# A change to a kernel

A Trainium2 kernel in raw Bass. Each change is traced through the code before it is run; then its result is given, and at the end why.

## The inputs

From the reference program:

~~~python
D_MODEL = 1024
BATCH = 1
SEQ = 256
DEPTH = 4
DEC_BATCH = 1
DEC_SEQ = 32
PAST_LEN = 128
CHUNK = 64
Q_BLOCK = 128
N_MIXERS = 3
N_A = (DEPTH + 2) // 3
N_B = (DEPTH + 1) // 3
N_C = DEPTH // 3
EPS = 1e-6
A_PROJ = 2
A_INNER = A_PROJ * D_MODEL
A_HEADS = 4
A_DH = A_INNER // A_HEADS
A_CONV = 4
B_HEADS = 16
B_DH = D_MODEL // B_HEADS
SB_SCALE = B_DH ** -0.5
C_HEADS = 16
C_Q_RANK = 384
C_KV_RANK = 256
C_NOPE = 64
C_ROPE = 32
C_VDIM = 64
C_SCALE = (C_NOPE + C_ROPE) ** -0.5
ROPE_THETA = 10000.0
D_FF = 4 * D_MODEL
kernel_name = 'hybrid_mlstm_stickbreak_mla_stream_step'
~~~

The reference program's inputs, by name, type and shape:

~~~text
x_prompt: float32 [1, 256, 1024]
x_sample: float32 [1, 32, 1024]
state_mlstm_C: float32 [2, 1, 4, 512, 512]
state_mlstm_n: float32 [2, 1, 4, 512]
state_mlstm_m: float32 [2, 1, 4]
state_mlstm_conv: float32 [2, 1, 3, 2048]
cache_sb_k: float32 [1, 1, 128, 16, 64]
cache_sb_v: float32 [1, 1, 128, 16, 64]
cache_mla_ckv: float32 [1, 1, 128, 256]
cache_mla_krope: float32 [1, 1, 128, 32]
norm_mix: float32 [4, 1024]
norm_mlp: float32 [4, 1024]
norm_final: float32 [1024]
a_w_up: float32 [2, 1024, 4096]
a_conv_w: float32 [2, 4, 2048]
a_conv_b: float32 [2, 2048]
a_w_q: float32 [2, 4, 512, 512]
a_w_k: float32 [2, 4, 512, 512]
a_w_v: float32 [2, 4, 512, 512]
a_w_gate: float32 [2, 6144, 8]
a_b_i: float32 [2, 4]
a_b_f: float32 [2, 4]
a_g_head: float32 [2, 2048]
a_skip: float32 [2, 2048]
a_w_down: float32 [2, 2048, 1024]
b_w_qkv: float32 [1, 1024, 3072]
b_w_o: float32 [1, 1024, 1024]
c_w_dq: float32 [1, 1024, 384]
c_g_q: float32 [1, 384]
c_w_uq: float32 [1, 384, 1536]
c_w_dkv: float32 [1, 1024, 288]
c_g_kv: float32 [1, 256]
c_w_ukv: float32 [1, 256, 16, 128]
c_w_o: float32 [1, 1024, 1024]
w_ff1: float32 [4, 1024, 4096]
w_ff2: float32 [4, 4096, 1024]
~~~

## The kernel

This version passes the check below. Parts that the changes do not touch are left out, as marked.

~~~python
import concourse.bass as bass
from concourse import mybir
from contextlib import ExitStack
F32 = mybir.dt.float32
F32R = mybir.dt.float32r
ACT = mybir.ActivationFunctionType
ALU = mybir.AluOpType
AX_X = mybir.AxisListType.X
D = 1024
TP, TS = 256, 32
T = TP + TS
PAST = 128
# ... lines 13 to 16 left out
CH, CNOPE, CROPE, CV = 16, 64, 32, 64
CQD = CNOPE + CROPE
# ... lines 19 to 21 left out
P = 128
# ... lines 23 to 25 left out
TK = T + PAST
RAW = 4
SPL = 4
# ... lines 29 to 76 left out
def hybrid_trunk_kernel(nc, d, o):
    ctx = ExitStack()
    with ctx:
        place = [((nc.sbuf_base + 31) // 32) * 32]
        def at(name, shape, offset, dt=F32):
            return nc.alloc_sbuf_tensor_at(name, shape, dt, offset=offset)
# ... lines 83 to 86 left out
        BLK = 4 * T
        o_x, o_xg, o_h = take(DB * BLK), take(2 * DB * BLK), take(64 * BLK)
        o_raw, o_hi, o_lo = take(RAW * 4096), take(SPL * 2048), take(SPL * 2048)
        o_mix, o_cp = take(32 * BLK + 24576), take(4096)
# ... lines 91 to 96 left out
        RAWT = at("RAWT", [P, RAW, 1024], o_raw)
        WHI = at("WHI", [P, SPL, 512], o_hi, F32R)
        WLO = at("WLO", [P, SPL, 512], o_lo, F32R)
# ... lines 100 to 143 left out
        ob = o_h + 48 * BLK
        C0 = at("C0", [P, 2, 4, 512], ob)
        SEL = at("SEL", [4, 4, P], ob + 16384)
        BQ = at("BQ", [P, DB, T], o_mix)
        BK = at("BK", [P, DB, 384], o_mix + DB * BLK)
        BKP = at("BKP", [P, DB, PAST], o_mix + DB * BLK + 12288)
        BATT = at("BATT", [P, 3, SBW], o_mix + DB * BLK + 12288 + 4096)
        BMASK = at("BMASK", [P, SBW], o_mix + DB * BLK + 12288 + 4096 + 12 * SBW)
        BTRI = at("BTRI", [P, 2, P], o_mix + DB * BLK + 12288 + 4096 + 16 * SBW)
# ... lines 153 to 155 left out
        BVT = at("BVT", [P, 3, D], oa + DB * BLK)
        BVP = at("BVP", [P, D], oa + DB * BLK + 12288)
        ob = o_h + 40 * BLK
        BKT = at("BKT", [P, 3, D], ob)
# ... lines 160 to 167 stand in the diff
        KRT = at("KRT", [32, T], o_tmp)
        oa = o_h + 8 * BLK
        CQF = at("CQF", [P, 3, T], oa)
        CKF = at("CKF", [P, 2, T], oa + 3 * BLK)
        CKV = at("CKV", [P, 2, TK], oa + 5 * BLK)
        CSQ = at("CSQ", [P, 3, T], oa + 5 * BLK + 8 * TK)
        CV3 = at("CV3", [P, 3, 2, T], oa + 8 * BLK + 8 * TK)
        CRST = at("CRST", [P, 2, T], oa + 14 * BLK + 8 * TK)
        KROPE = at("KROPE", [32, 2, T], o_mix + 42 * BLK)
        KPERM = at("KPERM", [32, 32], o_mix + 44 * BLK)
        CPAST = at("CPAST", [P, 288], oa + 16 * BLK + 8 * TK)
        COUT = at("COUT", [P, 3, 288], oa + 17 * BLK + 8 * TK)
        assert 20 * BLK + 8 * TK <= 24 * BLK
        CSS = at("CSS", [P, 2, T], o_tmp + 2 * BLK)
        ob = o_h + 40 * BLK
        CQH = at("CQH", [P, 3, T], ob, F32R)
        CQL = at("CQL", [P, 3, T], ob + 3 * BLK, F32R)
        CKH = at("CKH", [P, 2, TK], ob + 6 * BLK, F32R)
        CKL = at("CKL", [P, 2, TK], ob + 6 * BLK + 8 * TK, F32R)
# ... lines 187 to 193 stand in the diff
        CPS = at("CPS", [P, 160], ob + 6144)
        CPTS = at("CPTS", [P, 2, 2, P], ob + 6144 + 640)
        CST_ = at("CST_", [P, 2, 4, 2], ob + 6144 + 640 + 2048)
        CSTS = at("CSTS", [P, 4], ob + 6144 + 640 + 2048 + 64)
        assert ob + 6144 + 640 + 2048 + 96 <= o_h + 64 * BLK
        YF = at("YF", [P, DB, T], o_xg)
        YO = at("YO", [P, 3, D], o_h)
        PS = ctx.enter_context(nc.psum_tensor("PS", [P, 8, 512], F32))
        def sem(name):
            return ctx.enter_context(nc.semaphore(name))
        weight_in = [sem(f"weight_in{i}") for i in range(RAW)]
        weight_hi = sem("weight_hi_ready")
        weight_lo = sem("weight_lo_ready")
        unit_done = sem("unit_done")
        group_out = sem("group_out")
        ukv_done = sem("ukv_done")
        dve_own = sem("dve_own")
        act_own = sem("act_own")
        pool_own = sem("pool_own")
        const_in, rows_in, x_in = sem("const_in"), sem("rows_in"), sem("x_in")
        xpose_done, cols_out = sem("xpose_done"), sem("cols_out")
        xg_hi, xg_lo, ssum = sem("xg_hi"), sem("xg_lo"), sem("ssum")
        stat_done, var_out, y_out = sem("stat_done"), sem("var_out"), sem("y_out")
        h_sq, h_hi, h_lo = sem("h_sq"), sem("h_hi"), sem("h_lo")
        conv_first, conv_done, xc_out, xc_hi, xc_lo, xm_hi, xm_lo, sigz_out = [
            sem(n) for n in ("conv_first", "conv_done", "xc_out", "xc_hi", "xc_lo", "xm_hi", "xm_lo", "sigz_out")]
        mconst_in, gates_done, g8_out, gsel_done, f_out, fabs_out, rows_out = [
            sem(n) for n in ("mconst_in", "gates_done", "g8_out", "gsel_done", "f_out", "fabs_out", "rows_out")]
        mask_in, sel_in = sem("mask_in"), sem("sel_in")
        acol_done, vxp_done, vxp_out = [sem(n) for n in ("acol_done", "vxp_done", "vxp_out")]
        bcast_done, score_done, darg_out, dexp_out, em_out, dmask_out, prob_out, qw_out = [
            sem(n) for n in ("bcast_done", "score_done", "darg_out", "dexp_out", "em_out", "dmask_out",
                             "prob_out", "qw_out")]
        kxp_done, kg_out, num_done, hnum_out, mean_done, hc_out, hsq_out, hvar_done = [
            sem(n) for n in ("kxp_done", "kg_out", "num_done", "hnum_out", "mean_done", "hc_out", "hsq_out",
                             "hvar_done")]
        cp_done, cp_out, cs_done, cs_out, n_done, n_out = [
            sem(n) for n in ("cp_done", "cp_out", "cs_done", "cs_out", "n_done", "n_out")]
        hv_out, hy_out, sx_out, mo_out, mh_hi, mh_lo = [
            sem(n) for n in ("hv_out", "hy_out", "sx_out", "mo_out", "mh_hi", "mh_lo")]
        c0_in = [sem(f"c0_in{i}") for i in range(2)]
        cp_dma = [sem(f"cp_dma{i}") for i in range(2)]
        cs_dma = [sem(f"cs_dma{i}") for i in range(2)]
        cvs_done, cvs_out, cvs_dma, nst_done, nst_out, nst_dma, m_out, m_dma = [
            sem(n) for n in ("cvs_done", "cvs_out", "cvs_dma", "nst_done", "nst_out", "nst_dma", "m_out", "m_dma")]
        b_in, bxp_done, bxp_out, b_dma, bpad = [sem(n) for n in ("b_in", "bxp_done", "bxp_out", "b_dma", "bpad")]
        babs_out = sem("babs_out")
# ... lines 241 to 248 stand in the diff
        cs_sc, c_max, c_exp, c_nrm, c_xp, c_pt, c_o, c_ohi, c_olo = [
            sem(n) for n in ("c_scores_done", "c_max_out", "c_exp_out", "c_norm_out", "c_xpose_done", "c_pt_out",
                             "c_o_done", "c_o_hi", "c_o_lo")]
        ss_sc, ss_max, ss_exp, ss_nrm, ss_xp, ss_pt = [
            sem(n) for n in ("s_scores_done", "s_max_out", "s_exp_out", "s_norm_out", "s_xpose_done", "s_pt_out")]
# ... lines 254 to 259 stand in the diff
        @block.sync
        def _(sp):
            def dma(out, in_, s):
                sp.dma_start(out, in_).then_inc(s, 16)
            def slot_free(n):
                if n >= RAW:
                    sp.wait_ge(weight_lo, TILE_END[n - RAW])
            def tile(st, t, src):
                n, (k, m) = st.n0 + t, (src.shape[0] // P, src.shape[1])
                slot_free(n)
                dst = RAWT[:, n % RAW, 0:k * m].rearrange("p (k m) -> p k m", k=k)
                dma(dst, src.rearrange("(k p) m -> p k m", p=P), weight_in[n % RAW])
            def looped(st, w, g0, g1):
                with sp.Fori(g0, g1) as g:
                    for c in range(4):
                        sp.wait_ge(weight_lo, 8 * g + (st.u0 + 2 * c - 6))
                        dma(RAWT[:, c, :].rearrange("p (k m) -> p k m", k=2),
# ... lines 277 to 285 left out
            def rows(row, slot, src):
# ... lines 287 to 303 left out
            for i in range(DEPTH):
                if i % 3 == 0:
# ... lines 306 to 310 left out
                    with sp.Fori(1, 4) as q:
                        for z in range(2):
                            for c in range(4):
                                sp.wait_ge(weight_lo, 16 * q + (st.u0 + 8 * z + 2 * c - 6))
# ... lines 315 to 317 left out
                    if la:
                        for b in range(2):
                            sp.wait_ge(cp_dma[b], 16 * 8 * la)
                        sp.wait_ge(cvs_dma, 32 * la)
# ... lines 322 to 333 left out
                    sp.wait_ge(unit_done, st.u1)
# ... lines 335 to 337 left out
                    sp.wait_ge(cvs_out, la + 1)
                    dma(o["p_conv"][la, 0].rearrange("j (b f) -> (j b) f", f=P), CVS[0:48, :], cvs_dma)
                    dma(o["s_conv"][la, 0].rearrange("j (b f) -> (j b) f", f=P), CVS[48:96, :], cvs_dma)
                    sp.wait_ge(vxp_out, 12 * (la + 1))
                    dma(MASKM[:], d["const_mask_ml"], mask_in)
                    sp.wait_ge(m_out, la + 1)
                    dma(o["p_m"][la, 0].rearrange("(h a) -> h a", a=1), SMALL[:, 6:7], m_dma)
                    dma(o["s_m"][la, 0].rearrange("(h a) -> h a", a=1), SMALL[:, 7:8], m_dma)
                    for h in range(AH):
                        U = AH * la + h
                        for b in range(4):
                            q = 4 * U + b
                            sp.wait_ge(cp_out, q + 1)
                            dma(o["p_C"][la, 0, h, b * P:(b + 1) * P, :], CPST[:, q % 2], cp_dma[q % 2])
                        sp.wait_ge(cs_out, U + 1)
                        dma(o["s_C"][la, 0, h].rearrange("(b p) e -> p b e", p=P), C0[:, h % 2], cs_dma[h % 2])
                        if h + 2 < AH:
                            sp.wait_ge(cs_dma[h % 2], 16 * (2 * la + h // 2 + 1))
                            dma(C0[:, h % 2], d["state_mlstm_C"][la, 0, h + 2].rearrange("(b p) e -> p b e", p=P),
                                c0_in[h % 2])
                    sp.wait_ge(nst_out, la + 1)
# ... lines 359 to 362 left out
                elif i % 3 == 1:
# ... lines 364 to 374 left out
                    sp.wait_ge(bxp_out, 14)
# ... lines 376 to 381 left out
                else:
# ... lines 383 to 385 left out
                    st, w = ST["dkv", i], d["c_w_dkv"][0]
                    for t in range(4):
                        tile(st, t, w[2 * t * P:2 * (t + 1) * P, :])
                    dma(CPAST[:, 0:CKR], d["cache_mla_ckv"][0, 0], c_in)
# ... lines 390 to 401 stand in the diff
                    sp.wait_ge(cxp_out, 3)
                    dma(o["p_ckv"][0, 0].rearrange("(a p) f -> p a f", p=P), COUT[:, 0:2, 0:CKR], c_dma)
                    dma(o["p_krope"][0, 0].rearrange("(a p) f -> p a f", p=P), COUT[:, 0:2, CKR:CKR + CROPE], c_dma)
                    dma(o["s_ckv"][0, 0], COUT[0:TS, 2, 0:CKR], c_dma)
# ... lines 406 to 414 left out
                for g in range(2):
                    for c in range(4):
                        tile(st, 16 * g + c, w[2 * c * P:2 * (c + 1) * P, 512 * g:512 * (g + 1)])
                    with sp.Fori(1, 4) as j:
                        for c in range(4):
                            sp.wait_ge(weight_lo, 8 * j + (st.u0 + 32 * g + 2 * c - 6))
                            dma(RAWT[:, c, :].rearrange("p (k m) -> p k m", k=2),
                                w[bass.ds(j * 1024 + c * 256, 256), 512 * g:512 * (g + 1)].rearrange(
                                    "(k p) m -> p k m", p=P), weight_in[c])
            sp.wait_ge(yo_out, 6)
            dma(o["y_prompt"][0].rearrange("(a p) f -> p a f", p=P), YO[:, 0:2], y_dma)
            dma(o["y_sample"][0], YO[0:TS, 2], y_dma)
            for s, n in ((y_dma, 32), (b_dma, 64), (c_dma, 64), (cvs_dma, 64), (nst_dma, 64), (m_dma, 64),
                         (cp_dma[0], 256), (cp_dma[1], 256), (cs_dma[0], 64), (cs_dma[1], 64)):
                sp.wait_ge(s, n)
        def stream(e, st, split, first=None, late_first=None, after=None, late=None, loop=False, at=5, more=None):
# ... lines 431 to 462 left out
        def _(act):
            own = [0]
            def link(ins):
                own[0] += 1
                ins.then_inc(act_own, 1)
                act.wait_ge(act_own, own[0])
            def split(st, j, c):
                if st.upt == 2:
                    if j is None:
                        j, c = divmod(c, 8)
                    slot, kk = c // 2, c % 2
                    if kk == 0:
                        act.wait_ge(weight_in[slot], 16 * j + (16 * (st.n0 // 4) + 16))
                    u = st.u0 + 8 * j + c
# ... lines 477 to 484 stand in the diff
                        act.wait_ge(weight_in[t % RAW], 16 * ((st.n0 + t) // RAW + 1))
                    act.wait_ge(unit_done, st.u0 + c - SPL + 1)
                    act.activation(WHI[:, (st.u0 + c) % SPL, 0:192], RAWT[:, t % RAW, 192 * k:192 * (k + 1)],
                                   ACT.Copy).then_inc(weight_hi, 1)
            def norm_hi(nu, half, g):
                act.wait_ge(group_out, g + 1)
                for b in range(4):
                    f = 4 * half + b
                    ins = act.activation(XGH[:, f, :], X[:, f, :], ACT.Copy,
# ... lines 494 to 501 left out
            def xc_half(la, x):
# ... lines 503 to 506 left out
                act.activation(XCF[:, :, 0:TP], CV_[:, :, 0:TP], ACT.Silu)
                act.activation(XCF[:, :, TP:T], CV_[:, :, 259:291], ACT.Silu).then_inc(xc_out, 1)
                act.wait_ge(xc_out, k + 1)
                act.activation(HH[:, 4 * x:4 * x + 4, :], XCF[:], ACT.Copy).then_inc(xc_hi, 1)
            def mlstm_up(i, la):
                st = ST["up", i]
                def after(g, b):
# ... lines 514 to 518 left out
                    act.wait_ge(group_out, st.g0 + g + 1)
# ... lines 520 to 533 left out
            def mlstm_qkv(i, la):
                up = ST["up", i]
                def gate(x):
                    act.wait_ge(group_out, up.g0 + 2 * x + 2)
# ... lines 538 to 541 left out
            def mlstm_mix(i, la):
                act.wait_ge(cvs_done, la + 1)
                act.activation(CVS[:], PS[0:96, 3, 0:P], ACT.Copy).then_inc(cvs_out, 1)
# ... lines 545 to 566 left out
                for h in range(AH):
# ... lines 568 to 570 left out
                    for b in range(4):
# ... lines 572 to 575 left out
                        act.activation(CPST[:, q % 2, :], PS[:, 4 + b, :], ACT.Copy).then_inc(cp_out, 1)
# ... lines 577 to 582 left out
                    act.activation(HH[:, 4 * h:4 * h + 4, :], HB[:], ACT.Copy).then_inc(mh_hi, 1)
                act.wait_ge(nst_done, la + 1)
                act.activation(NST[:], PS[0:32, 0, 0:P], ACT.Copy).then_inc(nst_out, 1)
            def sb_mix(i):
                for x in range(14):
                    act.wait_ge(bxp_done, x + 1)
                    if x < 2:
                        act.activation(BKP[:, 4 * x:4 * x + 4, :], PS[:, x % 8, :].rearrange("p (b t) -> p b t", b=4),
                                       ACT.Copy).then_inc(bxp_out, 1)
                    else:
# ... lines 593 to 595 left out
                        act.activation((BVT, BKT)[kv][0:n, tb, 512 * half:512 * (half + 1)], PS[0:n, x % 8, :],
                                       ACT.Copy).then_inc(bxp_out, 1)
                for s in range(BH + 4):
# ... lines 599 to 608 left out
                    if h >= 0 and h % 2:
                        act.wait_ge(bo_done, h + 1)
                        act.activation(HH[:, h // 2, :], PS[:, 5 + h // 2 % 2, 0:T], ACT.Copy).then_inc(bo_hi, 1)
            def mla_prep(i):
                act.wait_ge(cv_out, 1)
                link(act.activation(CV3[:, 1], CV3[:, 0], ACT.Ln))
                act.activation(CV3[:, 1], CV3[:, 1], ACT.Exp, scale=-0.5).then_inc(cy_out, 1)
                for b in range(3):
                    ins = act.activation(CQH[:, b, :], CQF[:, b, :], ACT.Copy, scale=COLS[:, GQ + b:GQ + b + 1])
                ins.then_inc(cq_hi, 1)
                act.wait_ge(ckv_out, 1)
                act.activation(CKH[:], CKV[:], ACT.Copy).then_inc(ck_hi, 1)
                act.wait_ge(kro_out, 1)
# ... lines 622 to 624 left out
                ins.then_inc(crep_out, 1)
                for tb, _, n in TBS:
                    act.wait_ge(cxp_done, tb + 1)
                    act.activation(COUT[0:n, tb, :], PS[0:n, 4 + tb, 0:288], ACT.Copy).then_inc(cxp_out, 1)
            def mla_mix(i):
                for s in range(CH + 3):
                    h = s
                    if h < CH and h % 4 == 0:
# ... lines 633 to 638 left out
                        act.activation(CPTS[0:TS, g % 2, 1, :], PS[0:TS, 7, P:2 * P], ACT.Copy).then_inc(ss_pt, 1)
# ... lines 640 to 649 left out
                    if 0 <= h < CH:
                        act.wait_ge(c_xp, h + 1)
                        act.activation(PTB[:, h % 2, :], PS[:, 2 + h % 2, 0:384], ACT.Copy).then_inc(c_pt, 1)
                    h = s - 3
                    if h >= 0 and h % 2:
                        act.wait_ge(c_o, h + 1)
                        act.activation(HH[:, h // 2, :], PS[:, 4 + h // 2 % 2, 0:T], ACT.Copy).then_inc(c_ohi, 1)
            for i in range(DEPTH):
# ... lines 658 to 679 left out
                def relu_hi(g, b):
                    act.wait_ge(group_out, g + (st.g0 + 1))
                    act.activation(TMP[:], TMP[:], ACT.Square).then_inc(h_sq, 1)
                    act.wait_ge(h_sq, g + (8 * i + 1))
                    act.activation(HH[:, bass.ds(4 * g, 4), :], TMP[:], ACT.Copy).then_inc(h_hi, 1)
# ... lines 685 to 694 left out
            for x in range(6):
# ... lines 696 to 698 left out
                act.activation(YO[0:n, tb, 512 * half:512 * (half + 1)], PS[0:n, (0, 1, 2, 3, 6, 7)[x], :], ACT.Copy) \
                   .then_inc(yo_out, 1)
        @block.vector
        def _(dve):
            own = [0]
            def link(ins):
                own[0] += 1
                ins.then_inc(dve_own, 1)
                dve.wait_ge(dve_own, own[0])
            def over4(ap, n=4):
                return ap.unsqueeze(1).to_broadcast([P, n, ap.shape[-1]])
            def split(st, j, c):
                if st.upt == 2:
                    if j is None:
# ... lines 713 to 720 stand in the diff
                    dve.wait_ge(weight_hi, st.u0 + c + 1)
                    dve.tensor_tensor(WLO[:, s, 0:192], RAWT[:, t % RAW, 192 * k:192 * (k + 1)],
                                      WHI[:, s, 0:192].bitcast(F32), ALU.subtract).then_inc(weight_lo, 1)
            def residual(st, g):
                dve.wait_ge(unit_done, st.done(g))
                dve.tensor_tensor(X[:, 4 * g:4 * g + 4, :], X[:, 4 * g:4 * g + 4, :], PS[:, 4 * g:4 * g + 4, 0:T],
                                  ALU.add).then_inc(group_out, 1)
            def norm_lo(nu, half):
                dve.wait_ge(xg_hi, 2 * nu + half + 1)
                for f in range(4 * half, 4 * half + 4):
                    ins = dve.scalar_tensor_tensor(XGL[:, f, :], X[:, f, :], COLS[:, gain(nu) + f:gain(nu) + f + 1],
                                                   XGH[:, f, :].bitcast(F32), ALU.mult, ALU.subtract)
# ... lines 733 to 744 left out
            for slot in range(5):
                n = (77, 112, 112, 64, 64)[slot]
                c0 = (0, cols_a(0), cols_a(1), cols_s(0), cols_s(1))[slot]
                link(dve.tensor_copy(COLS[:, c0:c0 + n], PS[:, slot, 0:n]))
            for half in range(2):
                dve.wait_ge(xpose_done, 2 + half)
                dve.tensor_copy(X[:, 4 * half:4 * half + 4, :], PS[:, 4 * half:4 * half + 4, 0:T]) \
                   .then_inc(group_out, 1)
                norm_lo(0, half) if half == 0 else None
            last = [lambda: None, lambda: norm_lo(0, 1)]
            def xm_half(la, x):
# ... lines 756 to 759 left out
                dve.tensor_tensor(HL[:, f, TP:T], TMPX[:, :, 262:294], HH[:, f, TP:T].bitcast(F32),
                                  ALU.subtract).then_inc(xm_lo, 1)
# ... lines 762 to 773 left out
            def xc_half(la, x):
                f = slice(4 * x, 4 * x + 4)
                dve.wait_ge(xc_hi, 4 * la + x + 1)
                dve.tensor_tensor(HL[:, f, :], XCF[:], HH[:, f, :].bitcast(F32), ALU.subtract).then_inc(xc_lo, 1)
            def mlstm_up(i, la):
                st = ST["up", i]
                def after(g, b):
# ... lines 781 to 785 left out
                    if g % 2 == 0:
# ... lines 787 to 798 left out
                        ins.then_inc(group_out, 1)
                    else:
                        dve.tensor_tensor(SIGZ[:, 4 * x:4 * x + 4, :], bank[:, :, 0:T], over4(RSTD[:]),
                                          ALU.mult).then_inc(group_out, 1)
# ... lines 803 to 812 left out
            def mlstm_qkv(i, la):
                st = ST["qkv", i]
                def after(x, b):
# ... lines 816 to 822 left out
                    ins.then_inc(group_out, 1)
                stream(dve, st, split, last[0], last[1], after)
                return lambda: after(11, 1)
            def mlstm_mix(i, la, evac_last):
# ... lines 827 to 881 left out
                for h in range(AH):
# ... lines 883 to 923 left out
                    dve.tensor_tensor(HL[:, H4, :], HB[:], HH[:, H4, :].bitcast(F32), ALU.subtract).then_inc(mh_lo, 1)
            def sb_mix(i, evac_last):
                evac_last()
                for s in range(BH + 4):
# ... lines 928 to 948 left out
                    if h >= 0 and h % 2:
                        dve.wait_ge(bo_hi, h // 2 + 1)
                        dve.tensor_tensor(HL[:, h // 2, :], PS[:, 5 + h // 2 % 2, 0:T],
                                          HH[:, h // 2, :].bitcast(F32), ALU.subtract).then_inc(bo_lo, 1)
            def sb_qkv(i):
                st = ST["bqkv", i]
                def after(x, b):
# ... lines 956 to 966 left out
                    ins.then_inc(group_out, 1)
                stream(dve, st, split, last[0], last[1], after)
                return lambda: after(5, 1)
            def mla_first(i):
                dve.wait_ge(unit_done, ST["dq", i].u1)
                rstd(2 * i)
                dve.tensor_tensor(CQF[:], PS[:, 0:3, 0:T], over4(RSTD[:], 3), ALU.mult).then_inc(group_out, 1)
            def mla_prep(i):
                dve.wait_ge(unit_done, ST["dkv", i].u1)
                for b in range(2):
                    dve.wait_ge(cp_dma[b], 16 * 8)
                dve.tensor_tensor(CKF[:], PS[:, 4:6, 0:T], over4(RSTD[:], 2), ALU.mult)
                dve.tensor_tensor(CKR_[:], PS[0:32, 6, 0:T], RSTD[0:32, :], ALU.mult).then_inc(group_out, 1)
                dve.wait_ge(cstat_done, 1)
# ... lines 981 to 987 stand in the diff
                dve.tensor_copy(CKRO[:, T:TK], PS[0:32, 2, 256:384]).then_inc(kro_out, 1)
                dve.wait_ge(cy_out, 1)
                v, y, t = (CV3[:, x].rearrange("p a t -> p (a t)") for x in range(3))
                newton(CRST[:].rearrange("p a t -> p (a t)"), v, y, t)
                dve.tensor_copy(CKV[:, :, T:TK], PS[:, 2, 0:256].rearrange("p (a t) -> p a t", a=2))
# ... lines 993 to 995 left out
                ins.then_inc(ckv_out, 1)
                dve.wait_ge(cq_hi, 1)
                for b in range(3):
                    ins = dve.scalar_tensor_tensor(CQL[:, b, :], CQF[:, b, :], COLS[:, GQ + b:GQ + b + 1],
                                                   CQH[:, b, :].bitcast(F32), ALU.mult, ALU.subtract)
                ins.then_inc(cq_lo, 1)
                dve.wait_ge(ck_hi, 1)
                dve.tensor_tensor(CKL[:], CKV[:], CKH[:].bitcast(F32), ALU.subtract).then_inc(ck_lo, 1)
# ... lines 1004 to 1026 stand in the diff
                    dve.tensor_copy(CVT[0:TS, 3, 256 * t:256 * (t + 1)], PS[0:TS, 7, 0:256]).then_inc(group_out, 1)
            def mla_mix(i):
                ukv_out(7)
                for s in range(CH + 3):
                    h = s
                    if h < CH and h % 4 == 0:
# ... lines 1033 to 1041 left out
                    if h < CH:
                        c = CST_[:, h % 2]
                        dve.wait_ge(cs_sc, h + 1)
# ... lines 1045 to 1048 left out
                    if 0 <= h < CH:
# ... lines 1050 to 1056 left out
                    if h >= 0 and h % 2:
                        dve.wait_ge(c_ohi, h // 2 + 1)
                        dve.tensor_tensor(HL[:, h // 2, :], PS[:, 4 + h // 2 % 2, 0:T],
                                          HH[:, h // 2, :].bitcast(F32), ALU.subtract).then_inc(c_olo, 1)
            for i in range(DEPTH):
# ... lines 1062 to 1096 left out
                def ff1_after(g, b):
# ... lines 1098 to 1102 left out
                    dve.scalar_tensor_tensor(TMP[:], PS[:, 4 * b:4 * b + 4, 0:T], 0.0, over4(RSTD[:]),
                                             ALU.max, ALU.mult).then_inc(group_out, 1)
                def ff1_late(g):
# ... lines 1106 to 1110 left out
                    dve.tensor_tensor(HL[:, bass.ds(4 * g, 4), :], TMP[:], HH[:, bass.ds(4 * g, 4), :].bitcast(F32),
                                      ALU.subtract).then_inc(h_lo, 1)
# ... lines 1113 to 1126 left out
        def _(pool):
            own = [0]
            def link(ins):
                own[0] += 1
                ins.then_inc(pool_own, 1)
                pool.wait_ge(pool_own, own[0])
            def squares(nu, half, g, done=None):
                pool.wait_ge(group_out, g + 1)
# ... lines 1135 to 1142 left out
            for i in range(DEPTH):
                la = i // 3
                if i % 3 == 0:
# ... lines 1146 to 1153 left out
                    for h in range(AH):
                        if h:
                            pool.wait_ge(mo_out, AH * la + h)
                        H4 = slice(4 * h, 4 * h + 4)
# ... lines 1158 to 1165 left out
                elif i % 3 == 1:
                    pool.wait_ge(group_out, ST["bqkv", i].g0 + 1)
                    pool.memset(BK[:, :, T:384], 0.0).then_inc(bpad, 1)
                    pool.wait_ge(b_in, 16 * 5)
                    for s in range(BH + 2):
# ... lines 1171 to 1175 left out
                        h = s - 2
                        if h >= 0:
                            pool.wait_ge(batt_out, h + 1)
                            pool.tensor_tensor(BATT[:, h % 3, :], BATT[:, h % 3, :], BMASK[:], ALU.mult) \
                                .then_inc(battm_out, 1)
                    res = ST["bo", i]
                else:
                    pool.wait_ge(group_out, ST["dq", i].g1)
                    link(pool.tensor_tensor(CSQ[:], CQF[:], CQF[:], ALU.mult))
                    link(pool.tensor_tensor(CSQ[:, 0, :], CSQ[:, 0, :], CSQ[:, 1, :], ALU.add))
                    link(pool.tensor_tensor(CSS[:, 0, :], CSQ[:, 0, :], CSQ[:, 2, :], ALU.add))
# ... lines 1187 to 1192 stand in the diff
                for half in range(2):
                    squares(2 * i + 2, half, ST["ff2", i].g0 + half)
        @block.tensor
        def _(pe):
            def mm(out, lhsT, rhs, start=True, stop=True, **kw):
                return pe.matmul(out, lhsT, rhs, start=start, stop=stop, **kw)
# ... lines 1199 to 1203 left out
            def unit(u, slot, b, cols, rh, rl, start, stop):
                pe.wait_ge(weight_lo, u + 1)
                for a, (c, m) in enumerate(cols):
                    out = PS[0:m, 4 * b + a, 0:rh.shape[-1]]
                    mm(out, WHI[:, slot, c:c + m], rh, start, False)
                    mm(out, WHI[:, slot, c:c + m], rl, False, False)
                    ins = mm(out, WLO[:, slot, c:c + m], rh, False, stop)
                ins.then_inc(unit_done, 1)
            FOUR = [(P * a, P) for a in range(4)]
            def banks_free(st, g):
                pe.wait_ge(group_out, g + (st.g0 - 1))
            def xg_group(st, g, b, nu=None, cols=FOUR):
                banks_free(st, g)
                for k in range(DB):
                    if nu is not None and k % 4 == 0:
                        pe.wait_ge(xg_lo, 2 * nu + k // 4 + 1)
                    unit(8 * g + (st.u0 + k), k % SPL, b, cols, XGH[:, k, :], XGL[:, k, :], k == 0, k == DB - 1)
            def stat(nu, evacuated):
                pe.wait_ge(ssum, 2 * nu + 2)
                pe.wait_ge(group_out, evacuated)
# ... lines 1224 to 1257 left out
            def mlstm_mix(i, la):
                st = ST["qkv", i]
                pe.wait_ge(group_out, st.g1)
# ... lines 1261 to 1367 left out
            def sb_mix(i):
                pe.wait_ge(group_out, ST["bqkv", i].g1)
# ... lines 1370 to 1386 left out
                for s in range(BH + 4):
                    h = s
                    if h < BH:
                        if h >= 5:
                            pe.wait_ge(bt_out, h - 4)
                        r, f = slice(64 * (h % 2), 64 * (h % 2) + 64), h // 2
                        z = PS[:, h % 5, :]
                        mm(z[:, 0:256], BK[r, f, 0:P], BQ[r, f, 0:TP], True, True, skip_group_check=True)
                        mm(z[:, 256:384], BK[r, f, P:TP], BQ[r, f, P:TP], False, True, skip_group_check=True)
                        mm(z[:, 384:416], BKP[r, f, :], BQ[r, f, TP:T], False, True, skip_group_check=True)
                        mm(z[:, 416:448], BK[r, f, TP:384], BQ[r, f, TP:T], False, True, skip_group_check=True) \
# ... lines 1398 to 1407 left out
                    if h >= 0:
# ... lines 1409 to 1411 left out
                        r, c = slice(64 * (h % 2), 64 * (h % 2) + 64), slice(64 * h, 64 * h + 64)
                        out, att = PS[r, 5 + h // 2 % 2, :], BATT[:, h % 3, :]
                        mm(out[:, 0:256], BVT[:, 0, c], att[:, 0:256], True, False)
                        mm(out[:, 128:256], BVT[:, 1, c], att[:, 256:384], False, True)
                        mm(out[:, 256:288], BVP[:, c], att[:, 384:416], True, False)
                        mm(out[:, 256:288], BVT[0:TS, 2, c], att[0:TS, 416:448], False, True).then_inc(bo_done, 1)
# ... lines 1418 to 1424 stand in the diff
                mm(PS[0:32, 3, 0:T], KPERM[:], CKR_[:])
                pe.wait_ge(css_out, 1)
                mm(PS[:, 0, 0:T], ONES[:], CSS[:, 0, :])
                mm(PS[:, 1, 0:T], ONES[:], CSS[:, 1, :]).then_inc(cstat_done, 1)
                pe.wait_ge(ckv_out, 1)
                pe.wait_ge(kro_out, 1)
# ... lines 1431 to 1434 left out
                pe.wait_ge(cxp_out, 3)
            def mla_up(i):
                st = ST["uq", i]
# ... lines 1438 to 1444 stand in the diff
                    for k in range(3):
                        if g == 0 and k == 0:
                            pe.wait_ge(cq_lo, 1)
                        u = st.u0 + 3 * g + k
                        unit(u, u % SPL, g % 2, [(0, CQD), (CQD, CQD)], CQH[:, k, :], CQL[:, k, :], k == 0, k == 2)
# ... lines 1450 to 1455 left out
                st = ST["ukv", i]
                pe.wait_ge(ck_lo, 1)
                for t in range(4):
                    u = st.u0 + 2 * t
                    pe.wait_ge(weight_lo, u + 2)
# ... lines 1461 to 1468 stand in the diff
                            ins = mm(out, WLO[:, S[k], c], CKH[:, k, :], False, k == 1)
                    ins.then_inc(ukv_done, 1)
                    pe.wait_ge(rot_out, 8)
                    banks_free(st, 2 * t + 1)
# ... lines 1473 to 1480 stand in the diff
                    ins.then_inc(unit_done, 2)
# ... lines 1482 to 1487 stand in the diff
                    if h < CH and h % 4 == 0:
                        g = h // 4
# ... lines 1490 to 1507 stand in the diff
                        xp(PS[:, 7, 0:128], CPS[:, 0:128])
                        xp(PS[0:32, 7, 128:256], CPS[:, 128:160]).then_inc(ss_xp, 1)
                    h = s - 2
                    if 0 <= h < CH:
# ... lines 1512 to 1518 left out
                    if h >= 0:
# ... lines 1520 to 1524 left out
                        r, c = slice(64 * (h % 2), 64 * (h % 2) + 64), slice(64 * h, 64 * h + 64)
# ... lines 1526 to 1532 left out
            for i in range(DEPTH):
# ... lines 1534 to 1564 left out
                for g in range(2):
                    banks_free(st, g)
                    def chunk(j, start, stop):
                        if g == 0:
                            pe.wait_ge(h_lo, 2 * j + (8 * i + 2))
                        for k in range(8):
                            kk = 8 * j + k
# ... lines 1572 to 1649 left out
~~~

## The check

Each version is built for the chip and then run in the instruction-level simulator with its race detector on. The run must end, and the outputs must be finite and agree with the reference within bounds. A version can fail by a data race, a semaphore race, a deadlock, NaN or inf, wrong values, a read of memory that it has not written, or a refusal by the build. The simulator fills memory that was never written with NaN and refuses most reads of bytes that still belong to an earlier tile. The race detector takes semaphore waits and drains, with what follows from them, as order. Queue order serves between TensorE's matmuls and transposes, except in the row-tile case below; on another engine it does not order a compute instruction's write after an earlier compute instruction's read, whatever the distance. It also counts as data races, when nothing orders them, two engines on one PSUM bank and 32-partition quadrant, reads included; two matmuls from different row tiles of one tiling mode into one bank and quadrant; and two Pool instructions in which different Q7 cores both read or both write the same 16 partitions, the cores being counted from each operand's start partition. A wait on an engine's compute instruction covers its earlier compute instructions. Most reads of SBUF or PSUM bytes last written under another tensor's name are refused, padding included.

## Change 1, to the kernel above

~~~diff
--- before.py
+++ after.py
@@ -160,8 +160,8 @@
         BKPT = at("BKPT", [P, D], ob + 12288)
         BE = at("BE", [P, 3, SBW], ob + 16384)
         BSP = at("BSP", [P, 3, SBW], ob + 16384 + 12 * SBW)
-        CQ96 = at("CQ96", [CQD, CH, T], o_mix)
-        CK96 = at("CK96", [CQD, CH, TK], o_mix + CH * BLK)
+        CQ96 = at("CQ96", [CQD + 2, CH, T], o_mix)
+        CK96 = at("CK96", [CQD + 2, CH, TK], o_mix + CH * BLK)
         CVT = at("CVT", [P, 4, 1024], o_mix + CH * BLK + CH * TK * 4)
         CKRO = at("CKRO", [32, TK], o_cp)
         CKR_ = at("CKR_", [32, T], o_cp + 4 * TK)
@@ -187,7 +187,6 @@
         ob += 6 * BLK + 16 * TK
         COSS = at("COSS", [CQD, 2, T], ob)
         PERM = at("PERM", [CQD, CQD], ob + 2 * BLK)
-        BMROW = at("BMROW", [1, 192], ob + 2 * BLK + 384)
         ob += 2 * BLK + 384 + 768
         PB = at("PB", [P, 2, 384], ob)
         PTB = at("PTB", [P, 2, 384], ob + 3072)
@@ -241,8 +240,8 @@
         bz_done, be_out, bsp_out, bspm_out, bs_done, bt_out, batt_out, battm_out, bo_done, bo_hi, bo_lo = [
             sem(n) for n in ("bz_done", "be_out", "bsp_out", "bspm_out", "bs_done", "bt_out", "batt_out",
                              "battm_out", "bo_done", "bo_hi", "bo_lo")]
-        c_in, css_out, cstat_done, cv_out, cy_out, cq_hi, cq_lo, ckv_out, ck_hi, ck_lo, kro_out, crep_out = [
-            sem(n) for n in ("c_in", "css_out", "cstat_done", "cv_out", "cy_out", "cq_hi", "cq_lo", "ckv_out",
+        c_in, cmask_out, cmask_in, css_out, cstat_done, cv_out, cy_out, cq_hi, cq_lo, ckv_out, ck_hi, ck_lo, kro_out, crep_out = [
+            sem(n) for n in ("c_in", "cmask_out", "cmask_in", "css_out", "cstat_done", "cv_out", "cy_out", "cq_hi", "cq_lo", "ckv_out",
                              "ck_hi", "ck_lo", "kro_out", "crep_out")]
         cxp_done, cxp_out, c_dma, rot_done, rot_out = [
             sem(n) for n in ("cxp_done", "cxp_out", "c_dma", "rot_done", "rot_out")]
@@ -254,6 +253,10 @@
         yf_out, yo_done, yo_out, y_dma = [sem(n) for n in ("yf_out", "yo_done", "yo_out", "y_dma")]
         block = ctx.enter_context(nc.Block())
         TBS = [(0, 0, P), (1, P, P), (2, TP, TS)]
+        def by_head(ap):
+            return ap.rearrange("p (h y e) -> p h y e", h=4, y=2)
+        def by_part(ap):
+            return ap.rearrange("p (y h e) -> p h y e", h=4, y=2)
         def gain(nu):
             i, mlp = divmod(nu, 2)
             return NFIN if nu == 2 * DEPTH else (NMLP if mlp else NMIX) + DB * i
@@ -390,12 +393,17 @@
                     dma(CPAST[:, CKR:CKR + CROPE], d["cache_mla_krope"][0, 0], c_in)
                     dma(COSS[:], d["const_rope"], c_in)
                     dma(PERM[:], d["const_perm"], c_in)
-                    dma(BMROW[:], d["const_bmrow"], c_in)
                     dma(KROPE[:], d["const_rope_k"], c_in)
                     dma(KPERM[:], d["const_perm_k"], c_in)
                     st, w = ST["uq", i], d["c_w_uq"][0]
                     for t in range(8):
                         tile(st, t, w[:, 2 * CQD * t:2 * CQD * (t + 1)])
+                    sp.wait_ge(cmask_out, 2)
+                    for x in range(2):
+                        one = d["const_bmrow"][:, 0:P].unsqueeze(1).to_broadcast([1, CH, P])
+                        big = d["const_bmrow"][:, P:P + 64].unsqueeze(1).to_broadcast([1, CH, 64])
+                        dma(CQ96[CQD + x:CQD + x + 1, :, x * P:(x + 1) * P], one, cmask_in)
+                        dma(CK96[CQD + x:CQD + x + 1, :, x * P + 64:(x + 1) * P], big, cmask_in)
                     st, w = ST["ukv", i], d["c_w_ukv"][0].rearrange("c h e -> c (h e)")
                     for t in range(4):
                         tile(st, t, w[:, 512 * t:512 * (t + 1)])
@@ -477,8 +485,10 @@
                     if not isinstance(u, int) or u >= SPL:
                         act.wait_ge(unit_done, 8 * j + (st.u0 + c - SPL + 1))
                     w = WIDTH.get(st.name, 512)
-                    act.activation(WHI[:, c % SPL, 0:w], RAWT[:, slot, kk * w:(kk + 1) * w], ACT.Copy) \
-                       .then_inc(weight_hi, 1)
+                    hi, raw = WHI[:, c % SPL, 0:w], RAWT[:, slot, kk * w:(kk + 1) * w]
+                    if st.name == "ukv":
+                        hi, raw = by_part(hi), by_head(raw)
+                    act.activation(hi, raw, ACT.Copy).then_inc(weight_hi, 1)
                 else:
                     t, k = divmod(c, 3)
                     if k == 0:
@@ -713,8 +723,11 @@
                         j, c = divmod(c, 8)
                     w = WIDTH.get(st.name, 512)
                     dve.wait_ge(weight_hi, 8 * j + (st.u0 + c + 1))
-                    dve.tensor_tensor(WLO[:, c % SPL, 0:w], RAWT[:, c // 2, (c % 2) * w:(c % 2 + 1) * w],
-                                      WHI[:, c % SPL, 0:w].bitcast(F32), ALU.subtract).then_inc(weight_lo, 1)
+                    lo, hi = WLO[:, c % SPL, 0:w], WHI[:, c % SPL, 0:w].bitcast(F32)
+                    raw = RAWT[:, c // 2, (c % 2) * w:(c % 2 + 1) * w]
+                    if st.name == "ukv":
+                        lo, hi, raw = by_part(lo), by_part(hi), by_head(raw)
+                    dve.tensor_tensor(lo, raw, hi, ALU.subtract).then_inc(weight_lo, 1)
                 else:
                     t, k = divmod(c, 3)
                     s = (st.u0 + c) % SPL
@@ -981,7 +994,7 @@
                 dve.tensor_scalar(CV3[:, 0, 0, :], PS[:, 0, 0:T], 1.0 / CQR, EPS, ALU.mult, ALU.add)
                 dve.tensor_scalar(CV3[:, 0, 1, :], PS[:, 1, 0:T], 1.0 / CKR, EPS, ALU.mult, ALU.add) \
                    .then_inc(cv_out, 1)
-                dve.wait_ge(c_in, 16 * 7)
+                dve.wait_ge(c_in, 16 * 6)
                 link(dve.tensor_tensor(KRT[:], PS[0:32, 3, 0:T], KROPE[:, 1, :], ALU.mult))
                 link(dve.tensor_tensor(CKRO[:, 0:T], CKR_[:], KROPE[:, 0, :], ALU.mult))
                 dve.tensor_tensor(CKRO[:, 0:T], CKRO[:, 0:T], KRT[:], ALU.add)
@@ -1004,23 +1017,25 @@
             def uq_out(g, b):
                 st = ST["uq", 2]
                 dve.wait_ge(unit_done, st.done(g))
-                dve.tensor_tensor(CQ96[:, 2 * g:2 * g + 2, :], PS[0:CQD, 4 * b:4 * b + 2, 0:T],
+                dve.tensor_tensor(CQ96[0:CQD, 2 * g:2 * g + 2, :], PS[0:CQD, 4 * b:4 * b + 2, 0:T],
                                   CRST[0:CQD, 0, :].unsqueeze(1).to_broadcast([CQD, 2, T]), ALU.mult) \
                    .then_inc(group_out, 1)
             def rotate(g, b):
                 cos, sin = (COSS[:, x, :].unsqueeze(1).to_broadcast([CQD, 2, T]) for x in range(2))
                 dve.wait_ge(rot_done, g + 1)
                 rot = PS[0:CQD, 4 * b + 2:4 * b + 4, 0:T]
-                link(dve.tensor_tensor(CQ96[:, 2 * g:2 * g + 2, :], CQ96[:, 2 * g:2 * g + 2, :], cos, ALU.mult))
+                link(dve.tensor_tensor(CQ96[0:CQD, 2 * g:2 * g + 2, :], CQ96[0:CQD, 2 * g:2 * g + 2, :], cos, ALU.mult))
                 t = CSQ[0:CQD, 0:2, :]
                 link(dve.tensor_tensor(t, rot, sin, ALU.mult))
-                dve.tensor_tensor(CQ96[:, 2 * g:2 * g + 2, :], CQ96[:, 2 * g:2 * g + 2, :], t, ALU.add) \
+                dve.tensor_tensor(CQ96[0:CQD, 2 * g:2 * g + 2, :], CQ96[0:CQD, 2 * g:2 * g + 2, :], t, ALU.add) \
                    .then_inc(rot_out, 1)
             def ukv_out(g):
                 t, m = divmod(g, 2)
                 if m == 0:
                     dve.wait_ge(ukv_done, t + 1)
-                    dve.tensor_copy(CK96[0:64, 4 * t:4 * t + 4, :], PS[0:64, 0:4, 0:TK]).then_inc(group_out, 1)
+                    pair = CK96[0:64, 4 * t:4 * t + 4, :].rearrange("p (a j) s -> p a j s", j=2)
+                    dve.tensor_copy(pair[:, :, 0, :], PS[0:64, 0:2, 0:TK])
+                    dve.tensor_copy(pair[:, :, 1, :], PS[64:P, 0:2, 0:TK]).then_inc(group_out, 1)
                 else:
                     dve.wait_ge(unit_done, ST["ukv", 2].u0 + 2 * (t + 1))
                     dve.tensor_copy(CVT[:, 0:3, 256 * t:256 * (t + 1)], PS[:, 4:7, 0:256])
@@ -1187,6 +1202,11 @@
                     pool.wait_ge(group_out, ST["dkv", i].g1)
                     link(pool.tensor_tensor(CSQ[:, 0:2, :], CKF[:], CKF[:], ALU.mult))
                     pool.tensor_tensor(CSS[:, 1, :], CSQ[:, 0, :], CSQ[:, 1, :], ALU.add).then_inc(css_out, 1)
+                    pool.wait_ge(css_out, 1)
+                    pool.memset(CQ96[CQD:CQD + 2], 0.0).then_inc(cmask_out, 1)
+                    pool.wait_ge(cmask_out, 1)
+                    pool.memset(CK96[CQD:CQD + 2], 0.0).then_inc(cmask_out, 1)
+                    pool.wait_ge(cmask_out, 2)
                     res = ST["co", i]
                 for half in range(2):
                     squares(2 * i + 1, half, res.g0 + half)
@@ -1418,7 +1438,7 @@
                 pe.wait_ge(bo_lo, 8)
             def mla_prep(i):
                 pe.wait_ge(group_out, ST["dkv", i].g1)
-                pe.wait_ge(c_in, 16 * 7)
+                pe.wait_ge(c_in, 16 * 6)
                 for b in range(2):
                     xp(PS[:, 2, b * P:(b + 1) * P], CPAST[:, b * P:(b + 1) * P])
                 xp(PS[0:32, 2, 256:384], CPAST[:, CKR:CKR + CROPE])
@@ -1438,7 +1458,7 @@
                 def rot(g):
                     pe.wait_ge(group_out, st.g0 + g + 1)
                     for a in range(2):
-                        ins = mm(PS[0:CQD, 4 * (g % 2) + 2 + a, 0:T], PERM[:], CQ96[:, 2 * g + a, :])
+                        ins = mm(PS[0:CQD, 4 * (g % 2) + 2 + a, 0:T], PERM[:], CQ96[0:CQD, 2 * g + a, :])
                     ins.then_inc(rot_done, 1)
                 for g in range(8):
                     banks_free(st, g)
@@ -1461,8 +1481,8 @@
                     pe.wait_ge(rot_out, 7)
                     banks_free(st, 2 * t)
                     S = [(u + k) % SPL for k in range(2)]
-                    for a in range(4):
-                        c, out = slice(P * a, P * a + 64), PS[0:64, a, 0:TK]
+                    for a in range(2):
+                        c, out = slice(P * a, P * (a + 1)), PS[:, a, 0:TK]
                         for k in range(2):
                             mm(out, WHI[:, S[k], c], CKH[:, k, :], k == 0, False)
                             mm(out, WHI[:, S[k], c], CKL[:, k, :], False, False)
@@ -1473,8 +1493,7 @@
                     for kb, s0, n in ((0, 0, P), (1, P, P), (2, T, P), (3, TP, TS)):
                         out = PS[0:n, 4 + kb, 0:256]
                         for k in range(2):
-                            wh, wl = (w[:, S[k], :].rearrange("p (h e) -> p h e", h=4)[:, :, 64:128]
-                                      for w in (WHI, WLO))
+                            wh, wl = (w[:, S[k], 256:512] for w in (WHI, WLO))
                             mm(out, CKH[:, k, s0:s0 + n], wh, k == 0, False)
                             mm(out, CKL[:, k, s0:s0 + n], wh, False, False)
                             ins = mm(out, CKH[:, k, s0:s0 + n], wl, False, k == 1)
@@ -1482,6 +1501,7 @@
             def mla_mix(i):
                 pe.wait_ge(group_out, ST["ukv", i].g1)
                 pe.wait_ge(crep_out, 1)
+                pe.wait_ge(cmask_in, 16 * 4)
                 pe.wait_ge(rot_out, 8)
                 for s in range(CH + 3):
                     h = s
@@ -1490,18 +1510,16 @@
                         if g:
                             pe.wait_ge(ss_exp, g)
                         for a in range(4):
-                            q = CQ96[:, h + a, TP:T]
-                            mm(PS[32 * a:32 * a + 32, 6, 0:128], q, CK96[:, h + a, T:TK])
-                            ins = mm(PS[32 * a:32 * a + 32, 6, 128:160], q, CK96[:, h + a, TP:T])
+                            q = CQ96[0:CQD, h + a, TP:T]
+                            mm(PS[32 * a:32 * a + 32, 6, 0:128], q, CK96[0:CQD, h + a, T:TK])
+                            ins = mm(PS[32 * a:32 * a + 32, 6, 128:160], q, CK96[0:CQD, h + a, TP:T])
                         ins.then_inc(ss_sc, 1)
                     if h < CH:
                         if h >= 2:
                             pe.wait_ge(c_exp, h - 1)
                         z = PS[:, h % 2, :]
-                        mm(z[:, 0:128], CQ96[:, h, 0:128], CK96[:, h, 0:128], True, False)
-                        mm(z[:, 64:128], BMROW[:, 0:128], BMROW[:, 128:192], False, True)
-                        mm(z[:, 128:384], CQ96[:, h, 128:256], CK96[:, h, 0:256], True, False)
-                        mm(z[:, 320:384], BMROW[:, 0:128], BMROW[:, 128:192], False, True).then_inc(cs_sc, 1)
+                        mm(z[:, 0:128], CQ96[:, h, 0:128], CK96[:, h, 0:128])
+                        mm(z[:, 128:384], CQ96[:, h, 128:256], CK96[:, h, 0:256]).then_inc(cs_sc, 1)
                     if h < CH and h % 4 == 0:
                         g = h // 4
                         pe.wait_ge(ss_nrm, g + 1)
~~~

### Trace

1. Hunks in the diff's order.
 - CQ96 and CK96 grow from 96 to 98 partitions at the same offsets.
 - BMROW goes; `ob += 2 * BLK + 384 + 768` stays.
 - Semaphores cmask_out and cmask_in are added, and helpers by_head and by_part.
 - SP drops one c_in DMA; after the uq tiles it waits for cmask_out 2 and issues four DMAs on cmask_in.
 - The ACT and DVE splits permute the columns of ukv units.
 - The DVE c_in wait becomes 96.
 - uq_out and rotate name rows 0:CQD.
 - ukv_out does two copies from banks 0 and 1.
 - Pool gains two memsets and three waits.
 - The PE c_in wait becomes 96.
 - rot slices CQ96; ukv key products use two 128-column groups; values read columns 256:512.
 - mla_mix gains a cmask_in wait, slices the sample scores, and uses one matmul per prompt score block.

2. Layout. BLK = 1152. CQ96 covers o_mix to +18432, CK96 takes 16*416*4 = 26624 to +45056, and CVT takes 16384 to +61440. take(32 * BLK + 24576) is 61440. Only partitions 96 and 97 are newly used. KROPE at +48384 lies in CVT's bytes, on partitions 0:32, so the new rows miss it. PB's offset is unchanged.

3. c_in count. The former seven DMAs were two into CPAST, COSS, PERM, BMROW, KROPE and KPERM. Six remain, giving 96. Both printed waits say `16 * 6`. Any further wait on c_in would be in an unprinted line.

4. Could SP's new wait deadlock? The cmask_out increments follow Pool's css_out, which needs group_out at the end of dkv, hence the dkv tiles and units. Those tiles are issued before. uq tiles 4 to 7 need weight_lo from uq tiles 0 to 3, whose split may follow DVE's mla_prep. mla_prep needs cstat_done (css_out, c_in) and the ACT results, and all the c_in DMAs precede the uq tiles. Nothing Pool needs for the memsets sits behind SP's wait. The ukv tiles come later, only delayed. No cycle is formed.

5. Are the new rows ordered after the old users of o_mix? Among those are BQ, BK, BKP, BATT, BMASK and BTRI of layer 1. Pool's `pool.wait_ge(group_out, ST["dkv", i].g1)` sits behind DVE work that waited for unit_done from PE, later than all of PE's sb_mix, and PE's units waited for ACT and DVE splits. The layer 0 CPST output DMAs are waited for by DVE before the same group_out step. The unprinted mLSTM layout is not judged, though the printed CVS DMAs read only partitions 0:96.

6. Pool cores. The memset on partitions 96:98 starts at 96, so core 0 writes there, while the preceding tensor_tensor into CSS used core 6 for partition 96. `pool.wait_ge(css_out, 1)` separates them. cmask_out 1 separates the two memsets, and cmask_out 2 closes the second before squares. The semaphore has one incrementing engine, with each increment waited for, so the thresholds 1 and 2 have only one meaning.

7. Who writes rows 96 and 97? `memset(CQ96[CQD:CQD + 2])` fills 16*288 elements per row and the CK96 memset 16*416, under the names PE reads. SP waits for 2 and overwrites parts: x=0 row 96, CQ columns 0:128, CK columns 64:128; x=1 row 97, CQ 128:256, CK 192:256. Shapes are [1,16,128] and [1,16,64] on both sides, and only the source repeats, which the DMA page of the Trainium skill permits. Four completions give 64, matching `pe.wait_ge(cmask_in, 16 * 4)`, the only wait. DVE writes of 0:96 in the same bytes' columns touch other partitions.

8. Mask values. Old: columns 64:128 and 320:384 of z received one^T * big. New first block: row 96 gives one*big for keys 64:128, and row 97 has CQ zero. Second block, queries 128:256: row 96 is zero in CQ, and row 97 gives one*big at keys 192:256, which is z column 128+192 = 320 to 384. Equal. Each zero meets the finite constant that the old product also multiplied. Both score matmuls start and stop by default. The second start clears the bank's bits but keeps the data of z[:,0:128], which nothing later accumulates. K = 98 fits 128 rows.

9. Sample scores name 0:CQD in both operands, and rot uses PERM [96,96] with 96 rows. uq_out writes 96 rows from 96 PSUM rows. ACT's replication into CK96 is unprinted (622-624).

10. Split permutation. raw column h*128+y*64+e goes to y*256+h*64+e. Both views are [P,4,2,64], three free dims, which the three 3-D patterns of tensor_tensor hold if partitions are counted apart, as the SBUF page of the Trainium skill describes. lo, hi and raw use matching views, so the subtraction pairs element by element. Full width 512 is written in both WHI and WLO. That st.name equals "ukv" rests on the unprinted table.

11. Key products, t=0. a=0 takes columns 0:128, heads 0 and 1; a=1 takes 128:256, heads 2 and 3; output is [128,416] in one bank. pair[:, :, 0] gives heads 0,2 from PS[0:64], and pair[:, :, 1] heads 1,3 from PS[64:128]. For t=3 the heads are 12,14 and 13,15. Does moving partitions 64:128 to 0:64 break a rule? Both starts are quadrant boundaries, and there is one tensor input, so the two-SBUF-input hang cannot arise. The second copy's increment covers the first.

12. Banks. banks_free(st, 2t) awaits the key evacuation of t-1; for t=0 it awaits uq group 6, in banks 0 and 1. Banks 2 and 3 are left alone now. start is set only on k==0's first product, which clears all four quadrants of a bank with no other open group. Values: `w[:, S[k], 256:512]` is h*64+e, so CVT's order is the same as before, and banks 4 to 7 keep their waits.

13. Do later layers collide with the wider PE reads? PE's cmask_in wait brings the DMAs and memsets into PE's order, and any full-width writer already had to follow PE's reads of rows 0:96.

14. No fault is found in the printed lines. The riskiest new access is PE's 98-row score read. The full memsets plus `pe.wait_ge(cmask_in, 16 * 4)` close it. What remains is the unprinted replication slice, the stage name and builder limits. The forecast is a pass.

Verdict before the run: it passes the check (chance of passing: 85 in 100).

### Result

The version passed the check. It also gave the right result on a Trainium2 chip.

## Why change 1 passed

A near version failed with a data race:

~~~text
RaceCondition: Serialization hazard (Pool instruction with Q7 core 6 writing SBUF partitions 96-111 then Pool instruction with Q7 core 0 writing SBUF partitions 96-111): the earlier instruction is Pool instruction #96 and engine Pool is only synchronized with Pool instructions through #95 when the current instruction issues; two Q7 cores both reading, or both writing, the same 16 SBUF partitions at the same time can corrupt data and hang the Pool engine (seen on trn2 hardware). Make the Pool engine wait for the earlier instruction's completion before it issues the current one.
Earlier instruction:
[cut]
~~~

From that version to this one:

~~~diff
--- before.py
+++ after.py
@@ -397,5 +397,7 @@
                     dma(KPERM[:], d["const_perm_k"], c_in)
                     st, w = ST["uq", i], d["c_w_uq"][0]
-                    sp.wait_ge(cmask_out, 1)
+                    for t in range(8):
+                        tile(st, t, w[:, 2 * CQD * t:2 * CQD * (t + 1)])
+                    sp.wait_ge(cmask_out, 2)
                     for x in range(2):
                         one = d["const_bmrow"][:, 0:P].unsqueeze(1).to_broadcast([1, CH, P])
@@ -403,6 +405,4 @@
                         dma(CQ96[CQD + x:CQD + x + 1, :, x * P:(x + 1) * P], one, cmask_in)
                         dma(CK96[CQD + x:CQD + x + 1, :, x * P + 64:(x + 1) * P], big, cmask_in)
-                    for t in range(8):
-                        tile(st, t, w[:, 2 * CQD * t:2 * CQD * (t + 1)])
                     st, w = ST["ukv", i], d["c_w_ukv"][0].rearrange("c h e -> c (h e)")
                     for t in range(4):
@@ -1196,6 +1196,4 @@
                     res = ST["bo", i]
                 else:
-                    pool.memset(CQ96[CQD:CQD + 2], 0.0)
-                    pool.memset(CK96[CQD:CQD + 2], 0.0).then_inc(cmask_out, 1)
                     pool.wait_ge(group_out, ST["dq", i].g1)
                     link(pool.tensor_tensor(CSQ[:], CQF[:], CQF[:], ALU.mult))
@@ -1205,4 +1203,9 @@
                     link(pool.tensor_tensor(CSQ[:, 0:2, :], CKF[:], CKF[:], ALU.mult))
                     pool.tensor_tensor(CSS[:, 1, :], CSQ[:, 0, :], CSQ[:, 1, :], ALU.add).then_inc(css_out, 1)
+                    pool.wait_ge(css_out, 1)
+                    pool.memset(CQ96[CQD:CQD + 2], 0.0).then_inc(cmask_out, 1)
+                    pool.wait_ge(cmask_out, 1)
+                    pool.memset(CK96[CQD:CQD + 2], 0.0).then_inc(cmask_out, 1)
+                    pool.wait_ge(cmask_out, 2)
                     res = ST["co", i]
                 for half in range(2):
~~~

The easiest place to break is Pool's `pool.memset(CQ96[CQD:CQD + 2], 0.0)`. The memset starts at partition 96, and Pool's Q7 cores are counted from an operand's start, so core 0 writes 96-111. The preceding Pool write, `pool.tensor_tensor(CSS[:, 1, :], ...)`, starts at 0 and uses core 6 there. The rule comes from the message: two cores writing the same 16 partitions need a wait for the earlier instruction's completion. The GPSIMD page agrees that consecutive Pool instructions are no barrier between cores. `pool.wait_ge(css_out, 1)` supplies that completion here.

In the near version both memsets stood first in the branch, with no wait before them. Its message names core 6, then core 0, on 96-111, with Pool synchronized only through #95 and the earlier instruction being #96. Likely #96 is the last full-width Pool write of the previous layer's `squares`, and the later one the first memset; their lines are cut. `pool.wait_ge(cmask_out, 2)` likewise completes the memsets before later full-width work.

The mask itself holds. Both rows are zeroed, SP waits for 2 and writes four pieces, and PE waits for 64. Row 96 gives one*big at keys 64:128 in the block of queries 0:128, and row 97 gives one*big at keys 192:256 in the block of queries 128:256, which are z columns 320:384.

The trace in hindsight. Step 6 decided it: it found core 0 against core 6 at partition 96 and closed it with `pool.wait_ge(css_out, 1)`, the kind of pair the near version's message reports. Steps 7, 8 and 12 recount correctly: 4 DMAs give 64, column 128 + 192 = 320, and uq group 6 frees banks 0 and 1.



Steps 5, 9, 10 and 13 rested in part on left-out lines: the mLSTM layout and CPST's place, the replication into CK96, the stage name, and later writers. The pass settles these for the simulator, and the correct chip run shows right values there. Step 14 ranked PE's 98-row read as riskiest; the near run shows that the memset of step 6 was at least as exposed.

To carry over. When a Pool instruction starting at a nonzero partition is added beside full-width Pool instructions, count the Q7 cores from each operand's start and check for a completion wait on both sides.
